# A change to a kernel

A Trainium2 kernel in Tile. Each change is traced through the code before it is run; then its result is given, and at the end why.

## The inputs

From the reference program:

~~~python
D_MODEL = 1024
BATCH = 1
SEQ = 1024
DEPTH = 1
MLA_HEADS = 8
MLA_Q_LORA = 256
MLA_KV_LORA = 128
MLA_NOPE_DIM = 64
MLA_ROPE_DIM = 32
MLA_V_DIM = 64
ROPE_THETA = 10000.0
Q_BLOCK = 128
SC_DIM = 256
SC_WIDTH = 3
SSD_HEADS = 4
SSD_HEAD_DIM = 64
SSD_GROUPS = 2
SSD_STATE = 128
SSD_CONV_WIDTH = 4
SSD_CHUNK = 128
FFN_DIM = 2816
FFN_CONV_WIDTH = 3
NORM_EPS = 1e-6
MLA_QK_DIM = MLA_NOPE_DIM + MLA_ROPE_DIM
MLA_OUT = MLA_HEADS * MLA_V_DIM
SSD_DIM = SSD_HEADS * SSD_HEAD_DIM
SSD_CONV_DIM = SSD_DIM + 2 * SSD_GROUPS * SSD_STATE
SSD_IN = SSD_DIM + SSD_CONV_DIM + SSD_HEADS
IN_WIDTHS = (MLA_Q_LORA, MLA_KV_LORA, MLA_ROPE_DIM, SC_DIM, SC_DIM, SC_DIM, SSD_IN)
IN_SPLITS = tuple(int(v) for v in np.cumsum(IN_WIDTHS)[:-1])
D_IN = sum(IN_WIDTHS)
D_MIX = MLA_OUT + SC_DIM + SSD_DIM
N_HEADS_A = 4
HEAD_DIM_A = 64
W_A = N_HEADS_A * 2 * HEAD_DIM_A
N_HEADS_B = 4
HEAD_DIM_B = D_MODEL // 8
W_B = N_HEADS_B * HEAD_DIM_B
CONV_W = 4
MLSTM_CHUNK = 64
EPS = 1e-6
def setup_inputs(seed=0):
    out = dict(first_inputs(seed))
    for name, value in second_inputs(seed + 1).items():
        if name != "x":
            out[name + "_2"] = value
    return out
def setup_inputs(seed=0):
    import zlib
    import numpy as np
    out = dict(_drawn_inputs(seed))
    spreads = {}
    factors = {'norm_ffn_pre': 2.82,
     'norm_ffn_post': 11.037,
     'mla_q_norm': 8.0,
     'mla_kv_norm': 8.0,
     'ssd_conv_b': 7.781,
     'ssd_dt_bias': 22.368,
     'ssd_norm': 30.112,
     'norm_a_2': 111.666,
     'norm_b_2': 96.828,
     'ssd_a_log': 8.0,
     'ffn_conv_b': 4.972,
     'norm_post_2': 13.955}
    for name, (base, spread) in spreads.items():
        noise = np.random.default_rng([zlib.crc32(name.encode()), seed]).standard_normal(out[name].shape)
        drawn = base * np.exp(spread * noise) if base else spread * noise
        out[name] = __import__('jax').numpy.asarray(drawn.astype(out[name].dtype))
    for name, factor in factors.items():
        out[name] = (out[name] * factor).astype(out[name].dtype)
    return out
~~~

## The kernel

This version passes the check below. Parts that the changes do not touch are left out, as marked.

~~~python
import math
from contextlib import ExitStack
import numpy as np
import concourse.bass as bass
import concourse.tile as tile
from concourse import mybir
from concourse.masks import make_identity
from concourse._compat import with_exitstack
F32 = mybir.dt.float32
F32R = mybir.dt.float32r
BF16 = mybir.dt.bfloat16
I32 = mybir.dt.int32
AF = mybir.ActivationFunctionType
ALU = mybir.AluOpType
AX = mybir.AxisListType
PSUM = bass.MemoryType.PSUM
P = 128
S = 1024
D = 1024
NT = 8
EPS = 1e-6
NEG = -1e30
# ... lines 23 to 29 stand in the diff
    cp = ctx.enter_context(tc.tile_pool(name="const", bufs=1))
    sm = ctx.enter_context(tc.tile_pool(name="small", bufs=6))
    wp = ctx.enter_context(tc.tile_pool(name="wts", bufs=6))
    ap = ctx.enter_context(tc.tile_pool(name="arena", bufs=33))
    dp = ctx.enter_context(tc.tile_pool(name="dram", bufs=1, space=bass.MemoryType.DRAM))
    uid = [0]
    def nm(s):
        uid[0] += 1
        return f"{s}_{uid[0]}"
    def act_tile(shape, s="t", dt=F32):
        return ap.tile(shape, dt, tag="a", name=nm(s))
    def ex_tile(shape, s="ex"):
        return ap.tile(shape, F32, tag="ex", name=nm(s), bufs=4)
    def pt_tile(shape, s="pT", dt=F32):
        return ap.tile(shape, dt, tag="pT", name=nm(s), bufs=5)
    def ss_tile(shape, s="ss"):
        return ap.tile(shape, F32, tag="ssw", name=nm(s), bufs=2)
    def small(n, s="s"):
        return sm.tile([P, n], F32, tag=f"s{n}", name=nm(s))
    def mm(o, l, r, start, stop):
        nc.tensor.matmul(o, l, r, start=start, stop=stop)
    def pipeline(n, stages):
        for i in range(n + max(l for l, _ in stages)):
            for lag, f in stages:
                if 0 <= i - lag < n:
                    f(i - lag)
# ... lines 56 to 73 left out
    def rstd_of(ss, n, inv, s="r"):
        r = small(n, s)
        nc.gpsimd.tensor_scalar(out=r, in0=ss, scalar1=inv, scalar2=EPS, op0=ALU.mult, op1=ALU.add)
        nc.gpsimd.tensor_tensor(out=r, in0=r, in1=nhalf.to_broadcast([P, n]), op=ALU.pow)
        return r
    def bcast(src_row, n, dst, eng=None):
        (eng or nc.gpsimd).dma_start(out=dst, in_=src_row.partition_broadcast(P) if len(src_row.shape) == 1 else src_row.to_broadcast([P, n]))
    def gain_tile(name, mk=None, eng=None):
        g = (mk or act_tile)([P, D], "g")
        bcast(A[name], D, g, eng)
        return g
    def hl_tile(shape, s="w", dt=F32R):
        return wp.tile(shape, dt, tag="hl", name=nm(s))
    def raw_tile(shape):
        return wp.tile(shape, F32, tag="raw", name=nm("raw"), bufs=2)
    def split(raw, hi, lo):
        nc.scalar.copy(hi, raw)
        nc.vector.tensor_tensor(out=lo, in0=raw, in1=hi.bitcast(F32), op=ALU.subtract)
    def wunit(srcs, kt, n, arena=False):
        mk = act_tile if arena else hl_tile
        raw = raw_tile([P, kt, n])
        o = 0
        for s in srcs:
            w = s.shape[1]
            nc.sync.dma_start(out=raw[:, :, o:o + w], in_=s.rearrange("(k p) n -> p k n", p=P))
            o += w
        hi, lo = mk([P, kt, n], "whi", F32R), mk([P, kt, n], "wlo", F32R)
        split(raw, hi, lo)
        return hi, lo
    class HT:
        def __init__(self):
            self.t = {}
        def put(self, hf, j):
            if (hf, j) not in self.t:
                self.t[hf, j] = (act_tile([P, 2, 512], "hh", F32R), act_tile([P, 2, 512], "hl", F32R))
            return self.t[hf, j]
        def hi(self, hf, k):
            return self.t[hf, k // 2][0][:, k % 2, :]
        def lo(self, hf, k):
            return self.t[hf, k // 2][1][:, k % 2, :]
    def norm_stages(get, gain, H, mk=None, on_pool=0):
        st = {}
        def n1(t):
            xt = get(t)
            xn = (mk or ex_tile)([P, D], "xn")
            ss = small(1)
            nc.scalar.activation(out=xn, in_=xt, func=AF.Square, accum_out=ss)
            st[t] = (xt, xn, rstd_of(ss, 1, 1.0 / D))
        def n2(t):
            xt, xn, r = st[t]
            if 0 < t < on_pool:
                nc.scalar.mul(xn, xt, r)
                nc.gpsimd.tensor_tensor(out=xn, in0=xn, in1=gain, op=ALU.mult)
            else:
                nc.vector.scalar_tensor_tensor(out=xn, in0=xt, scalar=r, in1=gain, op0=ALU.mult, op1=ALU.mult)
        def n3(t):
            hf, o = t // 4, (t % 4) * P
            xn = st.pop(t)[1]
            if callable(H):
                return H(t, xn)
            for q in range(2):
                pt = p_tr([P, 4, P])
                for k in range(4):
                    nc.tensor.transpose(out=pt[:, k, :], in_=xn[:, (4 * q + k) * P:(4 * q + k + 1) * P], identity=ident)
                for j in range(2):
                    hi, lo = H.put(hf, 2 * q + j)
                    nc.scalar.copy(hi[:, :, o:o + P], pt[:, 2 * j:2 * j + 2, :])
                    nc.vector.tensor_tensor(out=lo[:, :, o:o + P], in0=pt[:, 2 * j:2 * j + 2, :],
                                            in1=hi[:, :, o:o + P].bitcast(F32), op=ALU.subtract)
        return n1, n2, n3
    def p_tr(shape=None):
        return ps.tile(shape or [P, 512], F32, tag="tp", name=nm("tp"), bufs=2)
# ... lines 146 to 149 left out
    def fm_mm(pt, w, H, kt):
        hi, lo = w
        for hf in range(2):
# ... lines 153 to 159 left out
    def tm_mm(o, units, H, t):
        hf, c = t // 4, (t % 4) * P
        ks = []
        for hi, lo in units:
            for k in range(hi.shape[1]):
                ks.append((hi[:, k, :], lo[:, k, :]))
        for k, (wh, wl) in enumerate(ks):
            hh, hl = H.hi(hf, k)[:, c:c + P], H.lo(hf, k)[:, c:c + P]
            mm(o, hh, wh, k == 0, False)
            mm(o, hh, wl, False, False)
            mm(o, hl, wh, False, k == len(ks) - 1)
    def tm_weights(w, cols, kc, arena=False):
        units = []
        n = sum(c1 - c0 for c0, c1 in cols)
        k = 0
        while k < 8:
            kk = min(kc, 8 - k)
            units.append(wunit([w[k * P:(k + kk) * P, c0:c1] for c0, c1 in cols], kk, n, arena))
            k += kk
        return units
    sc_bufs = [4]
    def p_sc():
        return ps.tile([P, 512], F32, tag="sc", name=nm("sc"), bufs=sc_bufs[0])
    def soft_scores(st, key, q, k, n, scale):
        pts, mx = [], small(2, "mx")
        for b in range(0, n, 512):
            w = min(512, n - b)
            last = b + w == n
# ... lines 188 to 197 left out
    def soft_exp(st, key, ex, scale):
        pts, nb = st[key]
        sums = small(2, "sum")
        for i, (pt, b, w) in enumerate(pts):
# ... lines 202 to 211 left out
    cp1 = c1.enter_context(tc.tile_pool(name="const1", bufs=1))
    feat = cp.tile([P, 14 * 8 + 4 * 44], F32, name="feat")
    with tc.tile_pool(name="psA", bufs=3, space=PSUM) as ps:
# ... lines 215 to 234 left out
        def tmp_tile(shape, s="tmp", dt=F32):
# ... lines 236 to 264 left out
        ang, rn, tt, c_tm, s_tm, ns_tm = [trig[:, i] for i in range(6)]
# ... lines 266 to 294 left out
        def a_tr(t):
# ... lines 296 to 302 left out
            hi, lo = cqT[hf]
            nc.scalar.copy(hi[:, :, o:o + P], pq)
            nc.vector.tensor_tensor(out=lo[:, :, o:o + P], in0=pq, in1=hi[:, :, o:o + P].bitcast(F32), op=ALU.subtract)
            hi, lo = ckT
            c0 = t * P
# ... lines 308 to 422 left out
        def p_ss():
            return ps.tile([P, 512], F32, tag=ss_tag[0], name=nm("ss"), bufs=ss_tag[1])
        g = {}
        for n_ in ("dt", "adt", "dfs", "dte", "dec", "tm"):
            g[n_] = cp1.tile([P, 8, 4], F32, name=f"ssd_{n_}")
# ... lines 428 to 462 left out
        def s_a(i):
# ... lines 464 to 468 left out
            w2 = ss_tile([P, 8, P], "ssw")
# ... lines 470 to 484 left out
        def s_b(i):
# ... lines 486 to 488 left out
            w1, w2 = sd[i]
# ... lines 490 to 496 left out
        def s_c(i):
            w1, w2 = sd[i]
            nc.gpsimd.tensor_tensor(out=w2[:, 4:6, :], in0=w2[:, 2:4, :], in1=w1[:, 4, :].unsqueeze(1).to_broadcast([P, 2, P]), op=ALU.mult)
        def s_d(i):
# ... lines 501 to 503 left out
            w1, w2 = sd[i]
# ... lines 505 to 546 left out
        NQ = 8
        def xbc_unit(m):
            pu = fm_unit(w_in, 1440 + m * P, H1)
            acc = act_tile([P, S], "xbc")
# ... lines 551 to 554 left out
        def load_kv():
            raw = ex_tile([P, 8, 2, 64], "rawkv")
# ... lines 557 to 564 left out
        def load_q(g):
            raw = raw_tile([P, 2, 4, P])
# ... lines 567 to 571 left out
            hi, lo = hl_tile([P, 2, 4, P]), hl_tile([P, 2, 4, P])
            split(raw, hi, lo)
            uq.append((hi, lo))
        def short_conv():
            for i in range(2):
# ... lines 577 to 580 left out
                ph = fm_unit(w_in, 928 + i * P, H1)
                nc.vector.tensor_tensor(out=ch, in0=ph, in1=ch, op=ALU.mult)
                acc = ex_tile([P, S], "scacc")
# ... lines 584 to 607 left out
        def project_k(pr):
# ... lines 609 to 615 left out
            wh, wl = kvh[:, 0, pr * P:(pr + 1) * P], kvl[:, 0, pr * P:(pr + 1) * P]
# ... lines 617 to 623 left out
        def project_q(pr, e):
            q2 = act_tile([P, S], "q")
            h = 2 * pr + e
            hi, lo = uq[h // 4]
            for hf, o in enumerate(p_halves()):
                c = slice(hf * 512, (hf + 1) * 512)
                for k in range(2):
                    wh, wl = hi[:, k, h % 4, :], lo[:, k, h % 4, :]
                    rh, rl = cqT[hf][0][:, k, :], cqT[hf][1][:, k, :]
# ... lines 633 to 644 left out
        for q in range(ns):
            fast = q < NQ
            t0 = 2 * q if fast else 2 * NQ + 4 * (q - NQ)
# ... lines 648 to 660 left out
        cols = [1440 + m * P for m in (0, 2, 4, 1, 3, 5)] + [c0 + i * P for i in range(2) for c0 in (672, 928, 416)]
        prefetch(cols[0])
        prefetch(cols[1])
        for n_, m in enumerate((0, 2, 4)):
# ... lines 665 to 671 left out
        for n_, f in enumerate(dense):
# ... lines 673 to 683 left out
    with ExitStack() as ph:
        ps = ph.enter_context(tc.tile_pool(name="psB", bufs=2, space=PSUM, reuse_waits="tile"))
        def p_tp():
            return ps.tile([P, 512], F32, tag="tp", name=nm("tp"), bufs=2)
        def p_av():
            return ps.tile([P, 512], F32, tag="av", name=nm("av"), bufs=1)
        order = [7, 0, 6, 1, 5, 2, 4, 3]
        asteps = [(pr, qt) for pr in range(4) for qt in order]
        at = {}
# ... lines 693 to 703 left out
        def a_tp(i, e):
# ... lines 705 to 707 left out
            for b in range(0, qt + 1, 4):
# ... lines 709 to 713 left out
                eng = nc.scalar.copy if e == 0 else nc.vector.tensor_copy
# ... lines 715 to 760 left out
    x2d = dp.tile([S, D], F32, name="x2d")
    with ExitStack() as ph:
        ps = ph.enter_context(tc.tile_pool(name="psC", bufs=3, space=PSUM, reuse_waits="tile"))
        def p2():
            return ps.tile([P, 1024], F32, tag="p2", name=nm("p2"))
        def load_out(wname, k0):
            return [wunit([A[wname][0][k * P:(k + 1) * P, :]], 1, 1024, arena=k >= k0) for k in range(8)]
        def out_proj(mixed, uo, gain, src, dst, extra, order, late=()):
# ... lines 769 to 779 left out
            def o_mm(t):
                sh, sl = st[t]
                pt = p2()
                for k in range(8):
                    ah, al = sh[k // 4][:, k % 4, :], sl[:, k, :]
                    for n in range(2):
                        o = pt[:, n * 512:(n + 1) * 512]
                        wh, wl = uo[k][0][:, 0, n * 512:(n + 1) * 512], uo[k][1][:, 0, n * 512:(n + 1) * 512]
# ... lines 788 to 791 left out
            def o_post(t):
                pt = st[t]
                xt = ex_tile([P, D], "xr")
# ... lines 795 to 818 left out
        def block_split(key, j, src, c):
            hi, lo = block_put(key, j)
# ... lines 821 to 823 left out
        def to_blocks(t, xn):
            c = slice((t % 4) * P, (t % 4 + 1) * P)
            pts = []
# ... lines 827 to 850 left out
        def blocks(c):
            f = lambda key, j: [x.bitcast(F32)[:, :, c] for x in HB[key, j]]
            tt = lambda eng, o, x, y, op: eng.tensor_tensor(out=o, in0=x, in1=y, op=op)
# ... lines 854 to 869 left out
                r = act_tile([P, 8, P], "raw")
                nc.sync.dma_start(out=r, in_=wu[:, c0:c0 + P].rearrange("(k p) n -> p k n", p=P))
                raws[p][q], raws[p][q + 1] = r[:, 0:4, :], r[:, 4:8, :]
        def sums(p, names, eng=None):
            a11, a12, a21, a22 = [raws[p][q] for q in (1, 2, 3, 4)]
            for n in names:
                x, y, op = {"S1": (a21, a22, ALU.add), "S2": (raws[p].get("S1"), a11, ALU.subtract), "S3": (a11, a21, ALU.subtract),
                            "S4": (a12, raws[p].get("S2"), ALU.subtract)}[n]
                raws[p][n] = xp.tile([P, 4, P], F32, name=n) if p == 1 and n == "S1" else pt_tile([P, 4, P], n)
                (eng or nc.gpsimd).tensor_tensor(out=raws[p][n], in0=x, in1=y, op=op)
        def lhs(p, n):
            x = raws[p][{1: 1, 2: 2, 4: 4, 5: "S1", 6: "S2", 7: "S3", 3: "S4"}[n]]
            w = hl_tile([P, 2, 4, P], "w")
            nc.scalar.copy(w[:, 0], x)
            nc.vector.tensor_tensor(out=w[:, 1], in0=x, in1=w[:, 0].bitcast(F32), op=ALU.subtract)
# ... lines 885 to 887 left out
        def product(p, n, pt):
            w = lhs_of.pop((p, n))
# ... lines 890 to 899 left out
            if n == 1:
                tu[p] = raw_tile([P, 512])
            if p in ug:
                g1, g2 = ug[p][:, 0:512], ug[p][:, 512:]
            if p in uu:
                u1, u2 = uu[p][:, 0:512], uu[p][:, 512:]
            u = tu.get(p)
            add = lambda o, x: nc.vector.tensor_tensor(out=o, in0=pt, in1=x, op=ALU.add)
            if n == 3:
                nc.scalar.copy(g2, pt)
            elif n == 7:
                nc.scalar.copy(u2, pt)
            elif n == 1:
                nc.scalar.copy(u, pt)
            elif n == 2:
                add(g1, u)
            elif n == 6:
                add(u, u)
                nc.gpsimd.tensor_tensor(out=u2, in0=u2, in1=u, op=ALU.add)
            elif n == 4:
                add(u1, u2)
            else:
                add(u, u)
                add(u2, u2)
                nc.gpsimd.tensor_tensor(out=g2, in0=g2, in1=u, op=ALU.add)
        ucount = [0]
        def u_tile(n):
            ucount[0] += 1
            return (ss_tile if ucount[0] % 3 == 0 else ex_tile)([P, S], n)
# ... lines 929 to 932 left out
        ALL = ("S1", "S2", "S4", "S3")
# ... lines 934 to 939 left out
        def step(pt):
            if len(seq) > AHEAD:
                ahead(*seq[AHEAD])
            p, n = seq.pop(0)
# ... lines 944 to 961 left out
    gd = [dp.tile([P, S], F32, name=f"gd{m}") for m in range(22)]
    gt = [[None] * 22, [None] * 22]
    with ExitStack() as ph:
        ps = ph.enter_context(tc.tile_pool(name="psU", bufs=8, space=PSUM, reuse_waits="tile"))
        acc = {}
        def taps(p, which):
            u, m = (ug.pop(p), p) if which == 0 else (uu.pop(p), 22 + p)
            a = acc[p, which] = u_tile("acc")
            nc.scalar.activation(out=a, in_=u, func=AF.Identity, scale=f_ffn(2, m), bias=f_ffn(3, m))
            conv_taps(a, u, f_ffn, 3, m)
        def gated(p):
            ag, au = acc.pop((p, 0)), acc.pop((p, 1))
            nc.scalar.activation(out=ag, in_=ag, func=AF.Silu)
            nc.gpsimd.tensor_tensor(out=au, in0=ag, in1=au, op=ALU.mult)
            nc.sync.dma_start(out=gd[p], in_=au)
        blocks(slice(0, 3 * P))
        blocks(slice(3 * P, 4 * P))
        while seq:
            p, n = step(ps.tile([P, 512], F32, tag="m", name=nm("m")))
            if due:
                due.pop(0)()
            if n == 5:
                due += [lambda p=p: taps(p, 1), lambda p=p: taps(p, 0), lambda: None, lambda p=p: gated(p)]
# ... lines 985 to 1047 stand in the diff
            nc.sync.dma_start(out=xt, in_=x1d[t * P:(t + 1) * P, :])
            o = ex_tile([P, D], "xo")
            ss = small(2)
            for n in range(2):
                nc.scalar.activation(out=o[:, n * 512:(n + 1) * 512], in_=ys[n], func=AF.Square, accum_out=ss[:, n:n + 1])
            nc.gpsimd.tensor_tensor(out=ss[:, 0:1], in0=ss[:, 0:1], in1=ss[:, 1:2], op=ALU.add)
            fin[t] = (xt, o, rstd_of(ss[:, 0:1], 1, 1.0 / D), ys)
        def f_2(t, g1):
            xt, o, r, ys = fin[t]
# ... lines 1057 to 1100 stand in the diff
    c2 = ExitStack()
    cp2 = c2.enter_context(tc.tile_pool(name="const2", bufs=1, reuse_waits="tile"))
    with ExitStack() as ph:
        ps = ph.enter_context(tc.tile_pool(name="psD", bufs=2, space=PSUM, reuse_waits="tile"))
        def p_tp():
            return ps.tile([P, 512], F32, tag="tp", name=nm("tp"), bufs=2)
        def p_pj():
# ... lines 1108 to 1125 stand in the diff
        p_tp()
        bc2 = ss_tile([P, 1024], "bc2")
        bcast(A["lambda_qk_2"].rearrange("o a b -> o (a b)"), 256, bc2[:, 0:256])
        bcast(A["b_if_2"], 8, bc2[:, 256:264])
        lam = cp2.tile([P, 4], F32, name="lam")
        l4 = bc2[:, 0:256].rearrange("p (a b) -> p a b", b=64)
        nc.vector.tensor_tensor(out=bc2[:, 264:328], in0=l4[:, 0], in1=l4[:, 1], op=ALU.mult)
        nc.vector.tensor_tensor(out=bc2[:, 328:392], in0=l4[:, 2], in1=l4[:, 3], op=ALU.mult)
        nc.vector.tensor_reduce(out=lam[:, 0:2], in_=bc2[:, 264:392].rearrange("p (a b) -> p a b", b=64), axis=AX.X, op=ALU.add)
        nc.scalar.activation(out=lam[:, 0:2], in_=lam[:, 0:2], func=AF.Exp)
        nc.vector.tensor_tensor(out=lam[:, 2:3], in0=lam[:, 1:2], in1=lam[:, 0:1], op=ALU.subtract)
        nc.vector.tensor_scalar(out=lam[:, 2:3], in0=lam[:, 2:3], scalar1=-LAM0, scalar2=None, op0=ALU.add)
        nlam = lam[:, 2:3]
        na8 = cp2.tile([P, 4], F32, name="na8")
        nc.vector.tensor_scalar(out=na8, in0=feat[:, 96:100], scalar1=1.0 - LAM0, scalar2=None, op0=ALU.mult)
        seqi = act_tile([P, S], "seqi", I32)
        nc.gpsimd.iota(seqi, pattern=[[1, S]], base=0, channel_multiplier=0)
# ... lines 1143 to 1149 stand in the diff
                if tl is qA or tl is qB:
# ... lines 1151 to 1156 stand in the diff
        m2T = lf
        C = cp2.tile([P, 2, 129], F32, name="ml_C")
        Cf = C.rearrange("p a b -> p (a b)")
        gA, gB, u1, u2 = t32("ml_gA", P, 32), Cf[0:32, 0:P], Cf[:, P:P + 32], Cf[:, P + 32:P + 64]
        ends, rowE, rowM, mcol, mb, nsel = t32("ml_ends", 2, 32), t32("ml_rowE", 64, 1), t32("ml_rowM", 72, 1), t32("ml_mcol", 1, 32), t32("ml_mb", 68), t32("ml_nsel", 32, 32)
        M2 = []
        def ml_gates():
            v8 = lambda a: a.rearrange("p (c h) -> p c h", h=4)
            fg, ig = gts[:, :, 4:8], gts[:, :, 0:4]
            nc.scalar.activation(out=v8(lf), in_=fg, func=AF.Abs)
            nc.scalar.activation(out=lf, in_=lf, func=AF.Exp, scale=-1.0)
            yield
            log1p(lf, u1, u2, w_)
            nc.vector.scalar_tensor_tensor(out=v8(lf), in0=fg, scalar=0.0, in1=v8(lf), op0=ALU.min, op1=ALU.subtract)
# ... lines 1171 to 1174 left out
            nc.vector.tensor_tensor(out=v8(w_), in0=ig, in1=v8(bT), op=ALU.subtract)
# ... lines 1176 to 1195 left out
            for c in range(NT):
                m0, ml = rowM[:, c * 4:c * 4 + 4], rowM[:, 36 + c * 4:40 + c * 4]
                nc.vector.tensor_tensor(out=ml, in0=m0, in1=rowE[:, c * 4:c * 4 + 4], op=ALU.max)
                nc.vector.tensor_tensor(out=rowM[:, c * 4 + 4:c * 4 + 8], in0=ml, in1=rowE[:, 32 + c * 4:36 + c * 4], op=ALU.add)
# ... lines 1200 to 1203 left out
            M2.append(b_)
# ... lines 1205 to 1214 left out
            nc.vector.tensor_tensor(out=win, in0=mbc, in1=m2T, op=ALU.subtract)
            nc.vector.tensor_tensor(out=enm, in0=bT, in1=m2T, op=ALU.add)
            nc.vector.tensor_tensor(out=wk, in0=w_, in1=mlb, op=ALU.subtract)
            nc.vector.tensor_tensor(out=dec, in0=mbc, in1=mlb, op=ALU.subtract)
# ... lines 1219 to 1224 left out
        def diff_qk(h):
            qA, qB, kA, kB = bufs[h % 2]
            sl8 = 8.0 * 2.0 ** (-2.0 * (h + 1))
            for tl, r0, r1 in ((kA, 64, 96), (kB, 0, 32)):
                nc.gpsimd.memset(tl[r0:r0 + 1, :], -sl8)
                nc.gpsimd.tensor_scalar(out=tl[r1:r1 + 1, :], in0=seqf[r1:r1 + 1, :], scalar1=sl8, scalar2=1.0, op0=ALU.mult, op1=ALU.mult)
            def sink(a, b):
                def f(hf, o):
                    c = slice(hf * 512, (hf + 1) * 512)
                    nc.scalar.copy(a[0:64, c], o[0:64])
                    nc.vector.tensor_copy(b[64:128, c], o[64:128])
                return f
            return [(h * P, sink(qA, qB)), (512 + h * P, sink(kA, kB))]
        def gate_a(h):
            def f(hf, o):
                c = slice(hf * 512, (hf + 1) * 512)
                sz = pt_tile([P, 512], "sz")
                nc.scalar.activation(out=sz, in_=o, func=AF.Silu)
# ... lines 1243 to 1269 stand in the diff
            h, qt = dsteps[i]
            qA, qB, kA, kB = bufs[h % 2]
            q, k = ((qA, kA), (qB, kB))[e]
            soft_scores(dt_, (i, e), q[:, qt * P:(qt + 1) * P], k, (qt + 1) * P, 0.125)
        def d_exp(i, e):
            soft_exp(dt_, (i, e), ex_tile([P, S], "dex") if e == 0 else ss_tile([P, S], "dex"), 0.125)
        def d_comb(i):
            n = (dsteps[i][1] + 1) * P
            e0, r0 = soft_rs(dt_, (i, 0))
            nc.gpsimd.tensor_scalar(out=e0[:, :n], in0=e0[:, :n], scalar1=r0, scalar2=1.0, op0=ALU.mult, op1=ALU.mult)
            e1, r1 = soft_rs(dt_, (i, 1))
            nc.vector.tensor_tensor(out=r1, in0=r1, in1=nlam, op=ALU.mult)
            nc.vector.scalar_tensor_tensor(out=e0[:, :n], in0=e1[:, :n], scalar=r1, in1=e0[:, :n], op0=ALU.mult, op1=ALU.add)
            dt_[i, "p"] = e0
        def d_tp(i):
            qt = dsteps[i][1]
            pp = dt_.pop((i, "p"))
            tl = []
            for b in range(0, qt + 1, 4):
# ... lines 1289 to 1292 left out
                pT = pt_tile([P, 4, P])
                nc.scalar.copy(pT[:, 0:w, :], tp[:, :w * P].rearrange("p (a b) -> p a b", b=P))
                tl.append(pT)
            dt_[i, "T"] = tl
        def d_av(i):
            h, qt = dsteps[i]
            tl = dt_.pop((i, "T"))
            pav = p_pj()
            for k in range(qt + 1):
                mm(pav[:, 0:P], tl[k // 4][:, k % 4, :], VA[k // 2][:, k % 2, h * P:(h + 1) * P], k == 0, k == qt)
            dt_[i, "o"] = pav
        def d_sq(i):
            pav = dt_[i, "o"]
            on = sm.tile([P, P], F32, tag="on", name=nm("on"), bufs=2)
# ... lines 1307 to 1313 left out
        def d_out(i):
            h, qt = dsteps[i]
            tp = p_tp()
            nc.tensor.transpose(out=tp[:, 0:P], in_=dt_.pop((i, "o")), identity=ident)
# ... lines 1318 to 1320 left out
        work = {0: lambda: diff_qk(1), 1: lambda: diff_qk(2) + gate_a(0), 2: lambda: diff_qk(3), 3: lambda: gate_a(1) + gate_a(2)}
        rate = [4, 6, 4, 3]
        for i in range(nd + 4):
            if i < nd and i % 8 == 0:
                oaT.append(act_tile([P, S], "oaT"))
                fill = fill_units(work[i // 8]())
            def adv(j):
                n_ = rate[i // 8] if i < nd else 2
                for _ in range(n_ * (j + 1) // 4 - n_ * j // 4):
# ... lines 1330 to 1354 left out
        for _ in fill:
            pass
    with ExitStack() as ph:
        ps = ph.enter_context(tc.tile_pool(name="psG", bufs=2, space=PSUM, reuse_waits="tile"))
        pj_bufs[0] = 2
        def p_big():
            return ps.tile([P, 1024], F32, tag="sc", name=nm("sc"), bufs=2)
        def decays(pr, res):
            res += [ss_tile([P, 4, 2, P], "Dm") for _ in range(2)]
            for c in range(NT):
# ... lines 1365 to 1374 left out
        def fm_job(c0, sink):
            def load():
                return wunit([w2[:, c0:c0 + P]], 8, P)
            def run(u):
                hi, lo = u
# ... lines 1380 to 1400 left out
        def jobs(js):
# ... lines 1402 to 1407 left out
        def ml_jobs(pr, res):
            res.update(q=[None] * 2, k=[None] * 2, v=[], o=[])
            def qk_sink(nme, e, m):
                def f(pt):
                    acc = act_tile([P, S], "mlc")
                    nc.scalar.activation(out=acc, in_=pt, func=AF.Identity, scale=f_qk(3, m))
                    conv_taps(acc, pt, f_qk, 4, m)
                    nc.scalar.activation(out=acc, in_=acc, func=AF.Silu)
                    res[nme][e] = acc
# ... lines 1417 to 1429 left out
        def gate_job(c0, tiles, h):
            def sink(pt):
                sz = act_tile([P, S], "sz")
                nc.scalar.activation(out=sz, in_=pt, func=AF.Silu)
                nc.gpsimd.tensor_tensor(out=tiles[h], in0=tiles[h], in1=sz, op=ALU.mult)
            return [fm_job(c0 + h * P, sink)]
        def ml_stages(pr, R, Dm):
            st = {}
            def s1(c):
                cs = slice(c * P, (c + 1) * P)
                ws = ex_tile([P, 1024], "mlw")
# ... lines 1441 to 1453 left out
            def s2(c):
                cs = slice(c * P, (c + 1) * P)
                ws, Sm, kw = st[c]
# ... lines 1457 to 1459 left out
                for e in range(2):
                    va = R["v"][c // 3][:, c % 3, e, :]
# ... lines 1462 to 1507 left out
        def spend(gen, ns):
            for t_ in gen:
                ns -= t_
                if ns <= 0:
                    return
        def ml_steps(pr, R, Dm, fill, ns):
            s1, s2, s3 = ml_stages(pr, R, Dm)
            for c in range(NT + 2):
                if c >= 2:
                    s3(c - 2)
                if c < NT:
                    s1(c)
                spend(fill, ns)
                if 1 <= c <= NT:
# ... lines 1522 to 1524 left out
        q0, k0, v0, o0 = ml_jobs(0, R0)
        q1, k1, v1, o1 = ml_jobs(1, R1)
        za3 = gate_job(1536, oaT, 3)
        seq = jobs(q0 + v0 + k0 + o0 + q1 + za3 + k1[:1] + o1 + k1[1:])
        dc = decays(0, D0)
        for _ in range(8):
            spend(seq, 5000)
            next(dc, None)
        while "o" not in R0 or len(R0["o"]) < 2 or R0.get("od", 0) < NT:
            spend(seq, 1)
        hbT += [act_tile([P, S], "hbT") for _ in range(2)]
        ml_steps(0, R0, D0, seq, 3000)
        dc = decays(1, D1)
        for _ in range(8):
            spend(seq, 4000)
            next(dc, None)
        for _ in seq:
            pass
        hbT += [act_tile([P, S], "hbT") for _ in range(2)]
        seq = jobs(v1 + sum([gate_job(4096, hbT, h) for h in range(2)], []))
        ml_steps(1, R1, D1, seq, 2600)
        for _ in seq:
            pass
        for _ in jobs(sum([gate_job(4096, hbT, h) for h in range(2, 4)], [])):
            pass
    c2.close()
    with ExitStack() as ph:
        ps = ph.enter_context(tc.tile_pool(name="psE", bufs=4, space=PSUM, reuse_waits="tile"))
        def split_full(tl):
            hi = act_tile([P, S], "yh", F32R)
            lo = act_tile([P, S], "yl", F32R)
            nc.scalar.copy(hi, tl)
            nc.vector.tensor_tensor(out=lo, in0=tl, in1=hi.bitcast(F32), op=ALU.subtract)
            return hi, lo
        class YT:
            def __init__(self, tiles):
                self.t = [split_full(t) for t in tiles]
            def hi(self, hf, k):
                return self.t[k][0][:, hf * 512:(hf + 1) * 512]
            def lo(self, hf, k):
                return self.t[k][1][:, hf * 512:(hf + 1) * 512]
        mg = [[None] * 2 for _ in range(4)]
        sgs = {}
        LAG = 2
        def m_gate(br, dd):
            pg = unit2(w2, (4616, 5640)[br] + dd * P, H3)
            sgs[dd] = ex_tile([P, S], "sg")
            nc.scalar.activation(out=sgs[dd], in_=pg, func=AF.Sigmoid)
        uys = {}
        def load_y(br, dd):
            return wunit([A[("w_a_2", "w_b_2")[br]][0][:, dd * P:(dd + 1) * P]], 4, P)
        def m_out(br, dd, Y):
            if br == 0 and dd % 2 == 0:
                mg[dd // 2] = [(ss_tile if dd == 6 else ex_tile if (dd, hf) == (4, 1) else act_tile)([P, 2, 512], "mg") for hf in range(2)]
            py = p2()
            fm_mm(py, uys.pop(dd, None) or load_y(br, dd), Y, 4)
            sg = sgs.pop(dd)
            for hf in range(2):
                c = slice(hf * 512, (hf + 1) * 512)
# ... lines 1584 to 1586 left out
                else:
                    nc.vector.tensor_tensor(out=sg[:, c], in0=py[:, c], in1=sg[:, c], op=ALU.mult)
                    nc.gpsimd.tensor_tensor(out=o, in0=o, in1=sg[:, c], op=ALU.add)
        for br, tiles in enumerate((oaT, hbT)):
# ... lines 1591 to 1599 left out
        g_o2 = gain_tile("norm_post_2")
        out_proj(mg, uo2, g_o2, x2d, out2, lambda get: [], range(NT), [])
_INS = [
    "x", "positions", "norm_mix_pre", "norm_mix_post", "norm_ffn_pre", "norm_ffn_post", "w_in", "mla_q_norm",
    "mla_w_q_up", "mla_kv_norm", "mla_w_kv_up", "sc_conv_w", "ssd_conv_w", "ssd_conv_b", "ssd_dt_bias",
    "ssd_a_log", "ssd_d", "ssd_norm", "w_out", "ffn_w_up", "ffn_conv_w", "ffn_conv_b", "ffn_w_down", "norm_pre_2",
    "norm_post_2", "w_in_2", "b_if_2", "conv_qk_2", "lambda_qk_2", "norm_a_2", "norm_b_2", "w_a_2", "w_b_2",
    "w_out_2",
]
def kernel(**inputs):
    import concourse.bacc as _bacc
    from concourse.bass_utils import run_bass_kernel_spmd as _run
    nc = _bacc.Bacc("TRN2", target_bir_lowering=False, num_devices=1)
    arrays, args = {}, {}
    for name in _INS:
        a = np.ascontiguousarray(inputs[name])
# ... lines 1616 to 1622 stand in the diff
~~~

## The check

Each version is built for the chip and then run in the instruction-level simulator with its race detector on. The run must end, and the outputs must be finite and agree with the reference within bounds. A version can fail by a data race, a semaphore race, a deadlock, NaN or inf, wrong values, a read of memory that it has not written, or a refusal by the build. The simulator fills memory that was never written with NaN and refuses most reads of bytes that still belong to an earlier tile. Tile gives a tile its slot at its first write; tiles of one tag take their slots in the order in which the code first writes them, while other ready work may be reordered; a deadlock over slots is found when the kernel is built. The race detector takes semaphore waits and drains, with what follows from them, as order. Queue order serves between TensorE's matmuls and transposes, except in the row-tile case below; on another engine it does not order a compute instruction's write after an earlier compute instruction's read, whatever the distance. It also counts as data races, when nothing orders them, two engines on one PSUM bank and 32-partition quadrant, reads included; two matmuls from different row tiles of one tiling mode into one bank and quadrant; and two Pool instructions in which different Q7 cores both read or both write the same 16 partitions, the cores being counted from each operand's start partition. A wait on an engine's compute instruction covers its earlier compute instructions. Most reads of SBUF or PSUM bytes last written under another tensor's name are refused, padding included.

## Change 1, to the kernel above

~~~diff
--- before.py
+++ after.py
@@ -23,7 +23,7 @@
 MLA_SCALE = 96.0 ** -0.5
 INV_FREQ = [float(v) for v in (1.0 / np.power(np.float64(10000.0), np.arange(0, 32, 2) / 32.0)).astype(np.float32)]
 @with_exitstack
-def tile_two_blocks(ctx: ExitStack, tc: tile.TileContext, A: dict, out: bass.AP):
+def tile_two_blocks(ctx: ExitStack, tc: tile.TileContext, A: dict, out: bass.AP, upto="all", dbg=None):
     nc = tc.nc
     x_in = A["x"][0]
     out2 = out[0]
@@ -985,63 +985,88 @@
         for f in due:
             f()
     wd = A["ffn_w_down"][0]
+    w2 = A["w_in_2"][0]
     H3 = HT()
     with ExitStack() as ph:
-        ps = ph.enter_context(tc.tile_pool(name="psF", bufs=2, space=PSUM, reuse_waits="tile"))
-        def g_tile(i, hf):
-            if hf == 0 and i >= 9:
-                return [pt_tile([P, 512], "g") for _ in range(2)]
-            mk = act_tile if hf == 1 or i < 6 else ss_tile if i < 8 else ex_tile
-            t_ = mk([P, 2, 512], "g")
-            return [t_[:, 0, :], t_[:, 1, :]]
-        def load_g(i):
-            for hf in range(2):
-                gt[hf][2 * i] = gt[hf][2 * i + 1] = g_tile(i, hf)
-                for e in range(2):
-                    nc.sync.dma_start(out=gt[hf][2 * i][e], in_=gd[2 * i + e][:, hf * 512:(hf + 1) * 512])
-        def acc_t():
-            return ps.tile([P, 512], F32, tag="acc", name=nm("acc"), bufs=6)
-        def down_pass(jobs, hook=None):
-            pts = {j: acc_t() for j in jobs}
-            cols = sorted({n for _, n in jobs})
-            halves = sorted({t // 4 for t, _ in jobs})
-            last = {}
-            for m in range(22):
-                for i in (range(3) if m == 0 else [m // 2 + 2]):
-                    if i < 11 and gt[0][2 * i] is None:
-                        load_g(i)
-                if len(cols) == 2:
-                    wh, wl = wunit([wd[m * P:(m + 1) * P, :]], 1, 1024)
-                    ws = {n: (wh[:, 0, n * 512:(n + 1) * 512], wl[:, 0, n * 512:(n + 1) * 512]) for n in cols}
+        ps = ph.enter_context(tc.tile_pool(name="psF", bufs=6, space=PSUM, reuse_waits="tile"))
+        KH = 11
+        groups = [(2 * i, min(2, KH - 2 * i)) for i in range(6)]
+        gq = {}
+        def load_g(key, i):
+            hf, kh = divmod(key, 2)
+            k0, n = groups[i]
+            t_ = pt_tile([P, 1, 512], "g") if n == 1 else act_tile([P, 2, 512], "g") if key != 3 else (ex_tile if i < 4 else ss_tile)([P, 2, 512], "g")
+            for e in range(n):
+                nc.sync.dma_start(out=t_[:, e, :], in_=gd[kh * KH + k0 + e][:, hf * 512:(hf + 1) * 512])
+            gq[key, i] = t_
+        def w_block(q, kh, n, i):
+            k0, m = groups[i]
+            t_ = (raw_tile if q in (2, 3) else lambda shape: act_tile(shape, "raw"))([P, m, 512])
+            r = (kh * KH + k0) * P
+            nc.sync.dma_start(out=t_, in_=wd[r:r + m * P, n * 512:(n + 1) * 512].rearrange("(k p) n -> p k n", p=P))
+            return t_
+        def tt(eng, o, x, y, op=ALU.add):
+            eng.tensor_tensor(out=o, in0=x, in1=y, op=op)
+        SUB = ALU.subtract
+        A11, A12, A21, A22 = 0, 1, 2, 3
+        wb = {}
+        def loads(q, i):
+            if q in (1, 7, 4, 2):
+                load_g({1: A11, 4: A22, 7: A21, 2: A12}[q], i)
+            for kh, n, qs in ((0, 0, (1, 4, 5, 6)), (0, 1, (4, 5, 6, 7)), (1, 1, (3, 4, 6, 7)), (1, 0, (2, 4))):
+                if q in qs:
+                    wb[q, i, kh, n] = w_block(q, kh, n, i)
+        def operands(q, i):
+            n = groups[i][1]
+            if q == 7:
+                l = act_tile([P, n, 512], "S3")
+                tt(nc.gpsimd, l, gq[A11, i], gq[A21, i], SUB)
+            else:
+                l = gq[{1: A11, 4: A22, 5: A21, 6: A21, 2: A12, 3: A12}[q], i]
+                if q == 5:
+                    tt(nc.gpsimd, l, l, gq[A22, i])
+                elif q == 6:
+                    tt(nc.gpsimd, l, l, gq[A11, i], SUB)
+                elif q == 3:
+                    tt(nc.gpsimd, l, l, gq[A21, i], SUB)
+            b11, b12, b21, b22 = [wb.pop((q, i, kh, c), None) for kh in range(2) for c in range(2)]
+            if q == 7:
+                tt(nc.vector, b22, b22, b12, SUB)
+            elif q in (4, 5, 6):
+                tt(nc.gpsimd if q == 4 else nc.vector, b12, b12, b11, SUB)
+                if q != 5:
+                    tt(nc.vector if q == 4 else nc.gpsimd, b22, b22, b12, SUB)
+                if q == 4:
+                    tt(nc.gpsimd, b21, b21, b22, SUB)
+            r = {1: b11, 2: b21, 3: b22, 4: b21, 5: b12, 6: b22, 7: b22}[q]
+            parts = []
+            for x, mk in ((l, lambda: act_tile([P, n, 512], "g", F32R)), (r, lambda: hl_tile([P, n, 512]))):
+                hi, lo = mk(), mk()
+                nc.scalar.copy(hi, x)
+                tt(nc.vector, lo, x, hi.bitcast(F32), SUB)
+                parts += [hi, lo]
+            return parts
+        yq = {}
+        def y_tiles(q):
+            ts_ = [act_tile([P, 2, 512], "y") for _ in range(2)]
+            yq[q] = [ts_[t // 2][:, t % 2, :] for t in range(4)]
+            return yq[q]
+        def rows_of(q, pts):
+            c = yq.get
+            for t in range(4):
+                if q in (1, 4, 7, 5):
+                    nc.scalar.copy((c(q) or y_tiles(q))[t], pts[t])
+                elif q == 2:
+                    tt(nc.vector, c(1)[t], pts[t], c(1)[t])
+                elif q == 3:
+                    tt(nc.vector, c(5)[t], pts[t], c(5)[t])
                 else:
-                    if m % 2 == 0:
-                        wh, wl = wunit([wd[m * P:(m + 2) * P, cols[0] * 512:cols[0] * 512 + 512]], 2, 512)
-                    ws = {cols[0]: (wh[:, m % 2, :], wl[:, m % 2, :])}
-                for hf in halves:
-                    ts_ = [t for t, _ in jobs if t // 4 == hf]
-                    a, b = (min(ts_) % 4) * P, (max(ts_) % 4 + 1) * P
-                    if m % 2 == 0:
-                        gh = gs_tile()
-                        gl = gs_tile()
-                        for i in range(2):
-                            gg = gt[hf][m + i][i]
-                            nc.scalar.copy(gh[:, i, a:b], gg[:, a:b])
-                            nc.vector.tensor_tensor(out=gl[:, i, a:b], in0=gg[:, a:b], in1=gh[:, i, a:b].bitcast(F32), op=ALU.subtract)
-                        last[hf] = (gh, gl)
-                    gh, gl = last[hf]
-                    for t, n in jobs:
-                        if t // 4 != hf:
-                            continue
-                        c = slice((t % 4) * P, (t % 4 + 1) * P)
-                        o = pts[t, n]
-                        mm(o, gh[:, m % 2, c], ws[n][0], m == 0, False)
-                        mm(o, gh[:, m % 2, c], ws[n][1], False, False)
-                        mm(o, gl[:, m % 2, c], ws[n][0], False, m == 21)
-                if hook:
-                    hook(m)
-            return pts
-        def gs_tile():
-            return act_tile([P, 2, 512], "gs", F32R)
+                    u2 = pt_tile([P, 512], "u2")
+                    tt(nc.vector, u2, pts[t], c(1)[t])
+                    tt(nc.gpsimd, c(7)[t], c(7)[t], u2)
+                    tt(nc.vector, c(4)[t], c(4)[t], c(7)[t])
+                    tt(nc.gpsimd, c(7)[t], c(7)[t], c(5)[t])
+                    tt(nc.gpsimd, c(5)[t], c(5)[t], u2)
         fin = {}
         def f_1(t, ys, g1):
             xt = ex_tile([P, D], "xr")
@@ -1057,44 +1082,54 @@
             for n in range(2):
                 c = slice(n * 512, (n + 1) * 512)
                 nc.vector.scalar_tensor_tensor(out=o[:, c], in0=ys[n], scalar=r, in1=g1[:, c], op0=ALU.mult, op1=ALU.mult)
-            (nc.gpsimd if t < 6 else nc.vector).tensor_tensor(out=o, in0=o, in1=xt, op=ALU.add)
+            nc.gpsimd.tensor_tensor(out=o, in0=o, in1=xt, op=ALU.add)
             fin[t] = o
-        y0 = down_pass([(t, 0) for t in range(6)])
-        ysv = {}
-        for t in range(6):
-            if t % 2 == 0:
-                yt_ = act_tile([P, 2, 512], "y0")
-            nc.vector.tensor_copy(yt_[:, t % 2, :], y0[t, 0])
-            ysv[t] = yt_[:, t % 2, :]
-        y1 = down_pass([(t, 1) for t in range(6)])
-        y2 = None
-        g_fp = gain_tile("norm_ffn_post")
-        g_p2 = gain_tile("norm_pre_2")
-        ysv1 = {}
-        for t in range(6):
-            if t % 2 == 0:
-                yt_ = act_tile([P, 2, 512], "y1")
-            nc.vector.tensor_copy(yt_[:, t % 2, :], y1[t, 1])
-            ysv1[t] = yt_[:, t % 2, :]
-        n1_, m2, m3 = norm_stages(lambda t: fin[t], g_p2, H3, ss_tile, 6)
-        def m1(t):
-            n1_(t)
-            nc.scalar.dma_start(out=x2d[t * P:(t + 1) * P, :], in_=fin[t])
-        def finish_some(m):
-            for lag, f in FIN:
-                t, r = divmod(m - lag, 3)
-                if r == 0 and 0 <= t < 6:
-                    f(t)
-        FIN = ((9, m3), (6, m2), (4, m1), (2, lambda t: f_2(t, g_fp)), (0, lambda t: f_1(t, [ysv[t], ysv1[t]], g_fp)))
-        y2 = down_pass([(6, 0), (6, 1), (7, 0), (7, 1)], finish_some)
-        for t in (6, 7):
-            f_1(t, [y2[t, 0], y2[t, 1]], g_fp)
-        finish_some(22)
-        finish_some(23)
-        for f in (lambda t: f_2(t, g_fp), m1, m2):
-            for t in (6, 7):
-                f(t)
-    w2 = A["w_in_2"][0]
+        FIN = ((0, lambda t: f_1(t, [yq[4][t - 4], yq[7][t - 4]] if t >= 4 else [yq[1][t], yq[5][t]], gains[0])),
+               (1, lambda t: f_2(t, gains[0])), (2, lambda t: m1(t)), (3, lambda t: m2(t)), (5, lambda t: m3(t)))
+        gains, norm = [], []
+        m1 = lambda t: norm[0](t)
+        m2 = lambda t: norm[1](t)
+        m3 = lambda t: norm[2](t)
+        def finish(s_, t0, every):
+            for lag, f in FIN[::-1]:
+                t, r = divmod(s_ - lag, every)
+                if r == 0 and 0 <= t < 4:
+                    f(t0 + t)
+        dorder = [(q, i) for q in (1, 4, 7, 5, 6, 2, 3) for i in range(6)]
+        ready = {}
+        LOAD = 5
+        for x in dorder[:LOAD]:
+            loads(*x)
+        for x in dorder[:2]:
+            ready[x] = operands(*x)
+        for n_, (q, i) in enumerate(dorder):
+            if n_ + LOAD < len(dorder):
+                loads(*dorder[n_ + LOAD])
+            if n_ + 2 < len(dorder):
+                ready[dorder[n_ + 2]] = operands(*dorder[n_ + 2])
+            if i == 0:
+                pts = [ps.tile([P, 512], F32, tag="acc", name=nm("acc")) for _ in range(4)]
+            lh, ll, rh, rl = ready.pop((q, i))
+            for k in range(groups[i][1]):
+                for t in range(4):
+                    c = slice(t * P, (t + 1) * P)
+                    first, last = i == 0 and k == 0, i == 5
+                    mm(pts[t], lh[:, k, c], rh[:, k, :], first, False)
+                    mm(pts[t], lh[:, k, c], rl[:, k, :], False, False)
+                    mm(pts[t], ll[:, k, c], rh[:, k, :], False, last)
+            if n_ == len(dorder) - 2:
+                uv = [tm_weights(w2, [(1024, 1280), (4608, 4616)], 3), tm_weights(w2, [(1280, 1536)], 4, arena=True)]
+            if i == 5:
+                rows_of(q, pts)
+                if q == 6:
+                    gains += [gain_tile("norm_ffn_post", ss_tile), gain_tile("norm_pre_2", ss_tile)]
+                    n1_, n2_, n3_ = norm_stages(lambda t: fin[t], gains[1], H3)
+                    def n1d(t):
+                        n1_(t)
+                        nc.scalar.dma_start(out=x2d[t * P:(t + 1) * P, :], in_=fin[t])
+                    norm += [n1d, n2_, n3_]
+            if q in (2, 3):
+                finish((6 if q == 3 else 0) + i, 4, 2)
     LAM0 = 0.8 - 0.6 * math.exp(-0.0)
     KS = 128.0 ** -0.5
     oaT, hbT = [], []
@@ -1108,18 +1143,22 @@
             return ps.tile([P, 512], F32, tag="pj", name=nm("pj"), bufs=pj_bufs[0])
         pj_bufs = [1]
         sc_bufs[0] = 5
+        def unit_half(o, w, hf, ks=range(8)):
+            hi, lo = w
+            for k in ks:
+                mm(o, hi[:, k, :], H3.hi(hf, k), k == 0, False)
+                mm(o, hi[:, k, :], H3.lo(hf, k), False, False)
+                mm(o, lo[:, k, :], H3.hi(hf, k), False, k == 7)
         def fill_units(units):
             loaded = [wunit([w2[:, c0:c0 + P]], 8, P) for c0, _ in units[:1]]
             for i, (c0, sink) in enumerate(units):
                 if i + 1 < len(units):
                     loaded.append(wunit([w2[:, units[i + 1][0]:units[i + 1][0] + P]], 8, P))
-                hi, lo = loaded.pop(0)
+                w = loaded.pop(0)
                 for hf in range(2):
                     o = p_sc()
                     for k in range(8):
-                        mm(o, hi[:, k, :], H3.hi(hf, k), k == 0, False)
-                        mm(o, hi[:, k, :], H3.lo(hf, k), False, False)
-                        mm(o, lo[:, k, :], H3.hi(hf, k), False, k == 7)
+                        unit_half(o, w, hf, (k,))
                         if k == 7:
                             sink(hf, o)
                         yield
@@ -1143,7 +1182,7 @@
         seqf = act_tile([P, S], "seqf")
         nc.vector.tensor_copy(seqf, seqi)
         bufs = []
-        for i in range(2):
+        def qk_tiles():
             qA, qB, kA, kB = [act_tile([P, S], "dqk") for _ in range(4)]
             for tl, (z0, r0, r1) in ((qA, (64, 64, 96)), (qB, (0, 0, 32)), (kA, (64, 64, 96)), (kB, (0, 0, 32))):
                 nc.gpsimd.memset(tl[z0:z0 + 64, :], 0.0)
@@ -1151,6 +1190,7 @@
                     nc.vector.tensor_copy(tl[r0:r0 + 1, :], seqf[r0:r0 + 1, :])
                     nc.gpsimd.memset(tl[r1:r1 + 1, :], 1.0)
             bufs.append((qA, qB, kA, kB))
+        qk_tiles()
         def t32(name, n=32, p=P):
             return cp2.tile([p, n], F32, name=name)
         lf, w_, bT, win, enm, wk, dec = [t32(f"ml_{i}") for i in range(7)]
@@ -1243,27 +1283,31 @@
                 nc.gpsimd.tensor_tensor(out=oaT[h][:, c], in0=oaT[h][:, c], in1=sz, op=ALU.mult)
             return [(1536 + h * P, f)]
         gts = cp2.tile([P, 8, 8], F32, name="gts")
-        VA = []
-        for j in range(2):
-            cols = [(1024 + j * 256, 1280 + j * 256)] + ([(4608, 4616)] if j == 0 else [])
-            if j == 1:
-                for _ in fill_units(diff_qk(0)):
-                    pass
-            u = tm_weights(w2, cols, 3 if j == 0 else 4)
+        VA = {}
+        def project_va(j, t):
             n = 264 if j == 0 else 256
-            for t in range(NT):
-                if j == 0 and t % 2 == 0:
-                    VA.append(act_tile([P, 2, 512], "va"))
-                pt = p_sc()
-                if j == 0 and t == 4:
-                    m3(5)
-                if j == 0 and t == 6:
-                    m3(6)
-                    m3(7)
-                tm_mm(pt[:, :n], u, H3, t)
-                nc.scalar.copy(VA[t // 2][:, t % 2, j * 256:(j + 1) * 256], pt[:, 0:256])
-                if j == 0:
-                    nc.vector.tensor_tensor(out=gts[:, t, :], in0=pt[:, 256:264], in1=bc2[:, 256:264], op=ALU.add)
+            if t // 2 not in VA:
+                VA[t // 2] = act_tile([P, 2, 512], "va")
+            pt = p_sc()
+            tm_mm(pt[:, :n], uv[j], H3, t)
+            nc.scalar.copy(VA[t // 2][:, t % 2, j * 256:(j + 1) * 256], pt[:, 0:256])
+            if j == 0:
+                nc.vector.tensor_tensor(out=gts[:, t, :], in0=pt[:, 256:264], in1=bc2[:, 256:264], op=ALU.add)
+        for i in range(8):
+            finish(i, 0, 1)
+            project_va(i // 4, 4 + i % 4)
+        first_units = [(c0, sink, wunit([w2[:, c0:c0 + P]], 8, P)) for c0, sink in diff_qk(0)]
+        def half_units(hf):
+            for c0, sink, w in first_units:
+                o = p_sc()
+                unit_half(o, w, hf)
+                sink(hf, o)
+        half_units(1)
+        finish(8, 0, 1)
+        for i in range(8):
+            project_va(i // 4, i % 4)
+        half_units(0)
+        qk_tiles()
         dsteps = [(h, qt) for h in range(4) for qt in order]
         dt_ = {}
         def d_scores(i, e):
@@ -1616,7 +1660,7 @@
         arrays[f"in_{name}_dram"] = a
         args[name] = nc.dram_tensor(f"in_{name}_dram", a.shape, mybir.dt.from_np(a.dtype), kind="ExternalInput").ap()
     out = nc.dram_tensor("out_0_dram", (1, S, D), F32, kind="ExternalOutput").ap()
-    with tile.TileContext(nc, schedule_with_timeline_sim=True) as tc:
+    with tile.TileContext(nc) as tc:
         tile_two_blocks(tc, args, out)
     r = _run(nc, [arrays], core_ids=[0])
     return r.results[0]["out_0_dram"]
~~~

### Trace

1. The hunks, in order.
 - Signature: `upto="all", dbg=None` are added; the printed lines do not read them.
 - FFN down projection: `down_pass` becomes seven block products of 6 groups each. It touches PSUM pool psF (tag acc, 6 bufs, plus tp from `p_tr`), arena tags a, ex, ssw and pT, and wts tags raw and hl.
 - `f_2`: the final add is always on gpsimd. The finishing stages run through `finish`, and `w2` moves up.
 - psD: `unit_half` is added, and `fill_units` calls it once per k.
 - `bufs`: `qk_tiles()` is called twice, at different places.
 - VA projection: `VA` is a dict, with `project_va`, `first_units` and `half_units`. It touches sc (5 banks), hl (6 slots), and arena tiles for uv[1] and va.
 - Host: the `schedule_with_timeline_sim` argument is dropped.

2. Is the seven-product algebra right? Keys 0..3 are A11, A12, A21, A22 by `hf, kh = divmod(key, 2)`.
 - q=7 uses A11-A21 times b22-b12.
 - q=5 uses A21+A22 (in place) times b12-b11.
 - q=6 subtracts A11 from that sum, times b22-(b12-b11).
 - q=4 uses A22 times b21-(b22-b12+b11), a negated T4.
 - q=3 uses A12 minus the q=6 left operand, times b22.
 In `rows_of`, q=6 gives u2=P6+P1 and y7=P7+u2. Then y4=P4'+y7 is C21, which is correct because P4' is already negated. Next y7+=P5 is C22 and y5+=u2. q=2 makes y1 into C11 and q=3 makes y5 into C12. The algebra closes.

3. Are the loads matched? q=4 takes all four blocks, q=7 takes (0,1) and (1,1), q=5 takes (0,0) and (0,1), q=6 takes three, q=2 takes (1,0), and q=3 takes (1,1). Every `b` used is non-None. The q=5 operands overwrite `gq[A21, i]` only after q=7 has read it in program order, and q=2 splits A12 before q=3 changes it.

4. Accumulation. `first` holds only at i=0, k=0. Group 5 has one k, so `last` is true once per tile. Each accumulator is [P,512] fp32, which is 2 KiB, one bank. psF uses 6 acc and 2 tp banks, 8 in all. psD uses tp 2, pj 1 and sc 5, also 8. The PSUM page's rule that the first matmul in a group clears the bits is met.

5. Engine legality of the new ops. `tt(nc.gpsimd, ...)` works on y, u2, g and weight blocks, all in SBUF. `tt(nc.vector, u2, pts[t], c(1)[t])` has one PSUM input. Both are legal.

6. Finishing schedule. With `every=2`, s runs 0..11. f_1 comes at 0,2,4,6 for t 4..7, and m3 (lag 5) at 5,7,9,11, so rows 4..7 finish inside psF. `gains` and `norm` are filled at q=6, i=5, before the first `finish` at q=2. In psD, `finish(i, 0, 1)` for i=0..7 and then `finish(8, 0, 1)` give m3(0) at 5 and m3(3) at 8. `project_va` for t=4..7 reads H3 half 1, already put. Rows 0..3 are read only after `finish(8, 0, 1)`. The order of values closes.

7. pT slots, 5 of them. At `rows_of(6)`, n_=29, loads reach index 34, which is q=2, i=4. The A12 group-5 tile is therefore not yet loaded. One A21 tile and the transient u2 tiles fit.

8. hl slots. `wp` has bufs=6 and `hl_tile` gives no override, so hl has 6 slots. In the product loop each `operands` call takes 2 (right hi and lo; the left pair is arena), and the lookahead of 2 keeps at most 6 alive. This closes.

9. hl slots for uv. At n_=40, `uv = [tm_weights(w2, [(1024, 1280), (4608, 4616)], 3), ...arena=True]`. For uv[0], kc=3 gives kk = 3, 3, 2, three units. Each unit takes hi and lo from `mk = act_tile if arena else hl_tile`, so there are 6 hl tiles. Index 41's operand pair was taken at n_=39, so the last two uv tiles wait for index 41's matmuls. Those need no uv tile. That wait ends, and afterwards uv[0] owns every hl slot. uv[1] sits in the arena.

10. When is uv[0] released? The first loop calls `project_va(i // 4, 4 + i % 4)`, so j=0 for t=4..7. The second loop calls `project_va(i // 4, i % 4)`, so j=0 for t=0..3. `tm_mm(pt[:, :n], uv[j], H3, t)` walks all 8 k, so it reads all three units each time. All six tiles therefore stay held until `project_va(0, 3)`.

11. What is allocated between the two loops? `first_units = [(c0, sink, wunit([w2[:, c0:c0 + P]], 8, P)) for c0, sink in diff_qk(0)]`. `diff_qk(0)` returns two entries, and `wunit` without arena takes two hl tiles each, 4 in all. Free hl slots number 6 - 6 = 0. The first `nc.scalar.copy(hi, raw)` waits for a uv[0] tile to be released, so for `project_va(0, 3)`.

12. Can reordering resolve this by running `project_va(0, 0..3)` early? `half_units(1)` stands before them:
 - `o = p_sc()`, `unit_half(o, w, hf)`, for two units.
 - `project_va` then takes `pt = p_sc()`.
 Both use tag sc. Tiles of one tag are first written in code order. So the first matmul into `pt` of `project_va(0, 0)` must come after the first matmuls into both `o` tiles, which read the `first_units` weights. Five sc buffers do not help, because the constraint is order and not capacity.

13. The cycle: first_units' hi waits for an hl slot. The slot waits for the matmuls of `project_va(0, 0..3)` on uv[0]. Those wait on tag order behind the `o` tiles of `half_units(1)`. The `o` tiles wait for first_units' weights. No member has a way out: the raw tiles (2) are transient, and the finish stages and uv[1] hold no hl tile. The removed code avoided this, since its j=0 loop ran all t, releasing its six tiles, before the next weight unit was needed.

14. Remaining places, briefly. The second `qk_tiles()` comes after `half_units(0)`, while `sink(qA, qB)` of h=0 reads bufs[0], built earlier. `diff_qk(1)` is called later, when bufs[1] exists. `unit_half(o, w, hf, (k,))` keeps start at k==0 and stop at k==7. The full arena count spans left-out lines and is not formed; a shortage there would also be a slot deadlock.

15. Weighing. The algebra, PSUM use and engine operands hold. The hl cycle of steps 9 to 13 does not depend on timing: six held, four wanted, and release only behind work that needs them. It is met while the kernel is built, before any simulated value. The forecast is a deadlock over slots.

Verdict before the run: it deadlocks (chance of passing: 4 in 100).

### Result

The version deadlocked.

~~~text
DeadlockException: Deadlock detected!
Tile whi_2189_11175 (needed by I-11177, InstTensorCopy from kernel.py::90) is waiting for a slot of tag 'hl' of pool 'wts' (bufs=6); all of that tag's slots are held by whi_2112_10693, whi_2115_10700, whi_2118_10707, wlo_2113_10694, wlo_2116_10701, wlo_2119_10708.
Tile raw_2221_11556 (needed by I-11557, InstDMACopy from kernel.py::98) is waiting for a slot of tag 'raw' of pool 'wts' (bufs=2); all of that tag's slots are held by raw_2188_11173, raw_2191_11179.
If the tiles on a line above must be live at the same time, raise bufs= for their tag or give some of them another tag.
  line 1663, in kernel: with tile.TileContext(nc) as tc:
~~~

## Trying a fix

Step 13 found this fault. The six `whi`/`wlo` holders of tag 'hl', 2112 to 2119, are `uv[0]`; waiting `whi_2189_11175` is the first of `first_units`, its raws being 2188 and 2191. The repair must place all `project_va(0, t)` before `first_units`; moving code needs no further slots.

~~~diff
--- before.py
+++ after.py
@@ -1297,4 +1297,8 @@
             finish(i, 0, 1)
             project_va(i // 4, 4 + i % 4)
+        for t in range(3):
+            project_va(0, t)
+        finish(8, 0, 1)
+        project_va(0, 3)
         first_units = [(c0, sink, wunit([w2[:, c0:c0 + P]], 8, P)) for c0, sink in diff_qk(0)]
         def half_units(hf):
@@ -1304,7 +1308,6 @@
                 sink(hf, o)
         half_units(1)
-        finish(8, 0, 1)
-        for i in range(8):
-            project_va(i // 4, i % 4)
+        for t in range(4):
+            project_va(1, t)
         half_units(0)
         qk_tiles()
~~~

The last reader of `uv[0]` now precedes the four 'hl' tiles of `first_units`, so six slots suffice. Rows 0 to 2 are put by `finish(7, 0, 1)`, row 3 by `finish(8, 0, 1)`. The arena needs about 29 of 33 slots for H3, `uv[1]`, `VA`, the first q/k set and `seqf`, then the second set follows `uv[1]`'s release. A race or wrong value hidden by the failed build remains the main risk. Chance of passing: 80 in 100.

The patched version passed the check.

The run confirms that the reordered code builds and passes the check; it was not run on a chip. The patch cures the slot cycle and adds no slots. It gives up running `half_units(1)` before rows 0..3 of `project_va(0, t)`; three of those rows now stand ahead of `finish(8, 0, 1)`. "The repair must place" is too strong: `wunit` also has its `arena` argument, which would take the four tiles from another tag.

## Why change 1 failed

The rule comes from Tile's slot allocation: a slot of a tag is free again only after its tile's last use, here its last reader, and, as the check states, tiles of one tag are first written in code order. New weights must not need a slot whose last reader has to wait for their own consumers. Before the change the whole j=0 loop, with the last reads of its weights, stood ahead of the next weight load.

On a chip. The build stops while the instructions are being ordered, so no program exists and nothing reaches a chip.

The trace in hindsight. The forecast of a slot deadlock was right. Steps 9 to 12 decided it.

Step 13 is false in "the raw tiles (2) are transient": both `raw` slots stay held in the deadlock, because their splits wait on `hl`, and the message lists `raw` as a second blocked tag. The cycle named there stands without it.

Step 14 left the arena count open, because it spans left-out lines. The message names no shortage of tag `a` in the failing build, and the patched version, which asks for no more arena tiles, builds and passes. No second fault showed.

To carry over. When a loop over tiles is split in two and new weights are loaded between the halves, count the slots of the weight tag still held for the second half, and check whether the work that frees them has to wait for the new load's consumers, through data or through the order of first writes of a tag.
